# A change to a kernel

A Trainium2 kernel in raw Bass. Each change is traced through the code before it is run; then its result is given, and at the end why.

## The inputs

From the reference program:

~~~python
D_MODEL = 1024
BATCH = 1
SEQ = 512
DEPTH = 2
HEAD_DIM = 64
DIFF_HEADS = D_MODEL // (4 * HEAD_DIM)
FOX_HEADS = D_MODEL // (2 * HEAD_DIM)
DIFF_QK = DIFF_HEADS * 2 * HEAD_DIM
DIFF_V = DIFF_HEADS * 2 * HEAD_DIM
FOX_QK = FOX_HEADS * HEAD_DIM
FOX_V = FOX_HEADS * HEAD_DIM
ATTN_IN_SPLIT = (DIFF_QK, DIFF_QK, DIFF_V, FOX_QK, FOX_QK, FOX_V, FOX_HEADS)
ATTN_IN_WIDTH = sum(ATTN_IN_SPLIT)
ATTN_OUT_WIDTH = DIFF_V + FOX_V
Q_BLOCK = 128
FORGET_BIAS_INIT = 3.0
RNN_BLOCK_W = 128
RNN_WIDTH = (4 * D_MODEL // 3) // RNN_BLOCK_W * RNN_BLOCK_W
RNN_BLOCKS = RNN_WIDTH // RNN_BLOCK_W
CONV_WIDTH = 4
RG_C = 8.0
D_FF = 4 * D_MODEL
PLE_DIM = 256
N_ATTN_LAYERS = (DEPTH + 1) // 2
N_REC_LAYERS = DEPTH // 2
NORM_EPS = 1e-6
SUBLN_EPS = 1e-5
DEPTH_2 = 1
SSM_GROUP = 16
SSM_STATE = 64
SSM_WIDTH = D_MODEL // 2
SSM_GROUPS = SSM_WIDTH // SSM_GROUP
N_HEADS = D_MODEL // HEAD_DIM
N_KV = N_HEADS // 4
HPG = N_HEADS // N_KV
ATTN_WIDTH = N_HEADS * HEAD_DIM
CMP_BLOCK = 32
def setup_inputs(seed=0):
    out = dict(first_inputs(seed))
    for name, value in second_inputs(seed + 1).items():
        if name != "x":
            out[name + "_2"] = value
    return out
def setup_inputs(seed=0):
    import zlib
    import numpy as np
    out = dict(_drawn_inputs(seed))
    spreads = {}
    factors = {'ln_mix_post': 2.949,
     'ln_mlp_pre': 3.106,
     'ln_mlp_post': 3.367,
     'ple_norm': 6.43,
     'attn_b_forget': 44.76,
     'diff_lambda_k2': 2.711,
     'diff_subln': 3.734,
     'rec_conv_b': 3.539,
     'rec_bx': 8.0,
     'rec_ba': 8.0,
     'ada_b_2': 8.0,
     'norm1_g_2': 8.0,
     'ssm_lam_re_2': 64.0,
     'ssm_lam_im_2': 64.0,
     'ssm_log_dt_2': 64.0,
     'ssm_b_re_2': 64.0,
     'ssm_b_im_2': 64.0,
     'ssm_c_re_2': 64.0,
     'ssm_c_im_2': 64.0,
     'ssm_w_glu_2': 7.04,
     'nsa_cmp_pos_2': 8.0,
     'nsa_cmp_w1_2': 4.662,
     'nsa_cmp_w2_2': 3.76,
     'norm2_g_2': 8.0,
     'moe_b_group_2': 8.0,
     'moe_b_expert_2': 36.123,
     'final_g_2': 7.774}
    for name, (base, spread) in spreads.items():
        noise = np.random.default_rng([zlib.crc32(name.encode()), seed]).standard_normal(out[name].shape)
        drawn = base * np.exp(spread * noise) if base else spread * noise
        out[name] = __import__('jax').numpy.asarray(drawn.astype(out[name].dtype))
    for name, factor in factors.items():
        out[name] = (out[name] * factor).astype(out[name].dtype)
    return out
~~~

## The kernel

This version passes the check below. Parts that the changes do not touch are left out, as marked.

~~~python
from contextlib import ExitStack
import math
import concourse.bass as bass
from concourse import mybir
ALU = mybir.AluOpType
ACT = mybir.ActivationFunctionType
AX = mybir.AxisListType.X
F32 = mybir.dt.float32
I32 = mybir.dt.int32
U32 = mybir.dt.uint32
P = 128
T = 512
TT = T // P
D = 1024
KD = D // P
HD = 64
# ... lines 17 to 33 left out
NC = 32
CMP_STRIDE = 16
XT = T + 2 * CMP_STRIDE
NW = NC + 1
# ... lines 38 to 60 left out
B_Q, B_KC, B_VC, B_KS, B_VS, B_KW, B_VW, B_GATE, B_U, B_MERGE = 0, 1024, 1280, 1536, 1792, 2048, 2304, 2560, 2608, 3120
def model_kernel(nc, t, out):
    ctx = ExitStack()
    with ctx:
# ... lines 65 to 67 left out
        def sem(name):
            if name not in sems:
                sems[name] = ctx.enter_context(nc.semaphore(name))
            return sems[name]
        hT = sb("hT", [P, KD, T])
        xnT = sb("xnT", [P, KD, T])
        big = sb("big", [P, 40, T])
# ... lines 75 to 90 left out
        ebuf = work[:, 3 * T:6 * T].rearrange("p (a n) -> p a n", a=3)
        tmpA = work[:, 16 * T:18 * T].rearrange("p (a n) -> p a n", a=2)
        tmpD = work[:, 18 * T:20 * T].rearrange("p (a n) -> p a n", a=2)
# ... lines 94 to 99 left out
        rot = sb("rot", [P, T])
        selb = sb("before", [P, P])
# ... lines 102 to 119 left out
        chunk_used = sem("chunk_used")
        bank_free = [sem(f"bank_free{i}") for i in range(NB)]
        turned = sem("turned")
        def bank_of(n):
            return banks[n % NB]
        def free_bank(ins, n):
            ins.then_inc(bank_free[n % NB], 1)
        def evacuated(eng, n, i=0, per=0):
            eng.wait_ge(bank_free[n % NB], n // NB + 1 + i * (per // NB))
# ... lines 129 to 131 left out
            def link(ins, wait=True):
                n[0] += 1
                ins.then_inc(s, 1)
                if wait:
                    eng.wait_ge(s, n[0])
                return n[0]
# ... lines 138 to 146 left out
        N_DIFF, N_FIRST, N_STEP = 4, 8, 24
# ... lines 148 to 170 left out
        FZ = [pbuf[0:8, 0, :], pbuf[0:8, 1, :], pbuf[0:8, 2, :], ebuf[0:8, 0, :], ebuf[0:8, 1, :]]
        CUM = ebuf[0:8, 2, :]
# ... lines 173 to 182 left out
        for i in range(2 * KR):
            if i < KR:
                REC_X.append(n_tile)
            else:
                REC_Y.append(n_tile)
            n_tile += 1
            if 1 <= i <= KR:
                REC_G.append(n_tile)
# ... lines 191 to 203 left out
        CONE, CNEG = [small[:, P * j:P * (j + 1)].rearrange("p (q n) -> p q n", q=TT) for j in range(2)]
        GT = small2[:, 0:192].rearrange("p (q n) -> p q n", q=TT)
# ... lines 206 to 219 left out
            return work[:, 8 * T + 288 + 16 * j:8 * T + 304 + 16 * j]
        ROT_B = [work[:, (10 + j) * T:(11 + j) * T].rearrange("p (i n) -> p i n", i=NST) for j in range(2)]
        ROT_T = work[:, 12 * T:13 * T]
        CRAW = work[:, 13 * T:14 * T].rearrange("p (c u n) -> p c u n", c=2, u=4)
# ... lines 224 to 237 stand in the diff
        TURNED_STATE = [big[:, 34, :], big[:, 35, :], big[:, 39, :], tmpA[:, 0, :]]
        SSM_INPUT, SSM_DENSE, SSM_TURN = [], [], [0]
        n_tile = 4
        for i in range(NST):
            SSM_INPUT.append(n_tile)
            n_tile += 2
            if i < N_WIN2:
                SSM_DENSE.append(n_tile)
                n_tile += 1
            if i % 4 == 2 and i < 12:
# ... lines 248 to 253 stand in the diff
        HALF = T // 2
        SSM_AT = 2
        QUARTERS = 4 + 4 * 32
        N_PAIRS = 20
# ... lines 258 to 266 left out
        def weight_sums(layer, k):
            if k % 2 == 0:
                return tmpD[:, 0, :], tmpD[:, 1, :], SELF[:, 0:T]
            return SELF[:, T:2 * T], rot[:, :] if layer == 0 else work[:, 0:T], rstd[:, :]
        def ssm_weights(sp):
# ... lines 272 to 275 left out
            for e in range(2):
                sp.dma_start(LOGDT[HD * e:HD * e + HD, :], ldt[e].partition_broadcast(HD), allow_slow_non_contiguous=True).then_inc(sem("ssm_loaded"), 16)
        def loads2(sp, ct, chunk):
            for n0 in WIN1:
# ... lines 280 to 282 left out
            for half in range(2):
                sp.dma_start(W2K[:, :, half * HD:(half + 1) * HD], w2[0].rearrange("(c p) d -> p c d", p=P)).then_inc(sem("w2_loaded"), 16)
            sp.dma_start(W2V, w2[1].rearrange("(c p) d -> p c d", p=P)).then_inc(sem("w2_loaded"), 16)
            for v in range(2):
                for c in range(2):
                    for half in range(2):
                        chunk(w_chunk(W["nsa_cmp_w1_2"][v], half * 8 * P, KD, c * P, P), KD, P)
            for n0 in WIN2:
# ... lines 291 to 350 left out
        def pool2(pool, link):
# ... lines 352 to 354 left out
            link(G.memset(CNEG, 0.0))
            for m, fill in ((CONE, 0.0), (CNEG, NEG)):
                G.affine_select(out=m, in_=m, compare_op=ALU.is_ge, fill=fill, base=-31, pattern=[[P, TT], [-CMP_STRIDE, NC]],
                                channel_multiplier=1).then_inc(sem("cmp_masks"), 1)
# ... lines 359 to 375 left out
            link(G.affine_select(out=MASKB, in_=MASKB, compare_op=ALU.is_ge, fill=0.0, base=0, pattern=[[2 * HD, 4], [-HD, 8]], channel_multiplier=1))
            G.affine_select(out=MASKB, in_=MASKB, compare_op=ALU.is_ge, fill=0.0, base=HD - 1, pattern=[[-2 * HD, 4], [HD, 8]],
# ... lines 378 to 381 left out
            for v in range(2):
                for g in range(4):
                    evacuated(pool, WIN1_TILE[0] + 2 * v + g // 2)
                    pool.wait_ge(sem("window_pad"), 2)
                    src = big[HD * (g % 2):HD * (g % 2) + HD, 24 + 2 * v + g // 2, :]
                    pool.dma_start(XW[v][0:HD, g, 0:T], src).then_inc(sem("windows"), 16)
                    pool.dma_start(XW[v][HD:P, g, 0:T - 1], src[:, 1:T]).then_inc(sem("windows"), 16)
            pool.wait_ge(sem("rotations"), 1)
            for i in range(NST):
                if i >= 2:
                    pool.wait_ge(sem("s_ready"), 2 * (i - 1))
                er, ei, t1, t2 = [x.rearrange("p (a b) -> p a b", a=16) for x in (pbuf[:, i % 2, :], ebuf[:, i % 2, :], pbuf[:, 2, :], ebuf[:, 2, :])]
                ar, ai = [ROT_A[j][:, i, :].unsqueeze(2).broadcast_to([P, 16, 32]) for j in range(2)]
                br, bi = [ROT_B[j][:, i, :].unsqueeze(1).broadcast_to([P, 16, 32]) for j in range(2)]
                if i:
                    pool.wait_ge(sem("e_ready"), i)
                link(G.tensor_tensor(er, ar, br, ALU.mult), wait=False)
                link(G.tensor_tensor(t1, ai, bi, ALU.mult), wait=False)
                link(G.tensor_tensor(ei, ar, bi, ALU.mult), wait=False)
                link(G.tensor_tensor(t2, ai, br, ALU.mult))
                link(G.tensor_tensor(er, er, t1, ALU.subtract))
# ... lines 403 to 409 stand in the diff
            pool.wait_ge(sem("merged"), KD)
            for j in range(N_XB):
                G.memset(XB[j], 0.0).then_inc(sem("x_cleared"), 1)
            gate, up = [t[name][0].rearrange("e (p k) n -> (e p) (k n)", p=P) for name in ("moe_w_gate_2", "moe_w_up_2")]
# ... lines 414 to 451 left out
        def pe2(pe, ct, open_tile, take_chunk, dense_tile, norm_sum, turn4, new_xn, attention):
            norm_sum(arena(20, KD))
            before = new_xn()
            for n in range(len(WIN1)):
                dense_tile([KD], lambda k: xnT[:, k, :], before=before if n == 0 else None)
            pe.wait_ge(sem("windows"), 16 * 16)
            for v in range(2):
                for c in range(2):
                    bank = open_tile()
                    for half in range(2):
                        w = slot_view(take_chunk(), KD, P)
                        for q in range(KD):
                            jp = half * KD + q
# ... lines 465 to 474 left out
            for hh in range(4):
                for g in range(4):
                    for c in range(2):
                        ins = pe.matmul(bank[hh * NC:(hh + 1) * NC, g * HD:(g + 1) * HD], HID[:, 1, c, g * NC:(g + 1) * NC], W2V[:, c, :],
# ... lines 479 to 484 stand in the diff
                    turn4(lambda a: big[:, 28 + z, a * P:(a + 1) * P], done="z_turned")
            def state_input(i):
                uu, ii = i // 4, i % 4
                for z in range(2):
                    if ii == 0:
                        evacuated(pe, t0 + SSM_TURN[uu] + z)
                    bank = open_tile()
                    pe.matmul(bank[:, :], ZT[uu % 2][z][:, ii * P:(ii + 1) * P], big[:, uu, :], start=True, stop=True).then_inc(turned, 1)
            def state_output(i):
                uu, ii = i // 4, i % 4
                if ii == 0:
                    for z in range(2, 4):
                        evacuated(pe, t0 + SSM_TURN[uu] + z)
                    if uu >= 2:
                        pe.wait_ge(sem("y_taken"), uu - 1)
                for z in range(2):
                    pe.wait_ge(sem("s_ready"), 2 * i + z + 1)
                    for half in range(2):
                        ins = pe.matmul(banks[5 + uu % 2][:, :], ZT[uu % 2][2 + z][:, ii * P:(ii + 1) * P], TURNED_STATE[2 * z + half],
                                        start=(ii == 0 and z + half == 0), stop=(ii == 3 and z + half == 2))
# ... lines 505 to 507 left out
            for i in range(NST):
                if i < N_WIN2:
                    dense_tile([KD], lambda k: xnT[:, k, :])
                if i % 4 == 2 and i < 12:
                    turn_z(i // 4 + 1)
                if i + 1 < NST:
                    state_input(i + 1)
# ... lines 515 to 526 stand in the diff
                    b = HD * odd
                    for j in range(8):
# ... lines 529 to 537 stand in the diff
            def qk2(s, h, qi):
                j, branch = (s - N_FIRST) // 2, s % 2
                b = HD * h
                return big[b:b + HD, 8 + j, qi * P:(qi + 1) * P], big[b:b + HD, kv_slot(branch, 2 * j + h), :]
            def v2(s, h, kb):
                g = (s - N_FIRST) // 4
                return VTOK[s % 2][:, kb, g * HD:(g + 1) * HD]
# ... lines 545 to 548 left out
            pe.wait_ge(sem("ssm_out"), 4)
            for n in range(KD):
                dense_tile([KD], lambda k: xnT[:, k, :])
                dense_tile([KD], lambda k: xnT[:, k, :])
                dense_tile([KD], lambda k: big[:, 8 + k, :])
                dense_tile([4], lambda k: big[:, k, :])
            for n in range(KD):
                dense_tile([KD], lambda k: mT[:, k, :], before=(lambda k: pe.wait_ge(sem("merged"), k + 1)) if n == 0 else None)
            norm_sum(arena(24, KD))
            before = new_xn()
            before(KD - 1)
# ... lines 560 to 565 left out
            for a in range(TT):
                for half in range(2):
                    turn4(lambda k: xnT[:, 4 * half + k, a * P:(a + 1) * P], done="h_turned")
            for a in range(TT):
                for half in range(2):
                    turn4(lambda k: hT[:, 4 * half + k, a * P:(a + 1) * P], done="htok_turned")
# ... lines 572 to 638 left out
                    turn_h(s - 1)
                if s + 1 < N_SLOT:
                    turn_x(s + 1)
                if s:
                    outputs(s - 1)
# ... lines 644 to 650 stand in the diff
                    act.wait_ge(chunk_used, ct.chunk)
                    act.wait_ge(sem("position_ready"), 2 * v + c + 1)
                    windows = bank_of(ct.tile)[:, 0:4 * NW].rearrange("p (g n) -> p g n", g=4)[:, :, 0:NC]
                    act_(HID[:, v, c, :].rearrange("p (g n) -> p g n", g=4), windows, ACT.Gelu_apprx_tanh, bias=PB[:, 2 * v + c:2 * v + c + 1])\
                        .then_inc(sem("hidden_cmp"), 1)
                    ct.tile += 1
            ct.tile += 2
            t0 = ct.tile
            def copy_z(uu):
                for z in range(4):
                    act.wait_ge(sem("z_turned"), 4 * uu + z + 1)
                    n = t0 + SSM_TURN[uu] + z
                    free_bank(act_(ZT[uu % 2][z], bank_of(n)[:, :], ACT.Copy), n)
            copy_z(0)
            for i in range(NST):
                if i < N_WIN2:
# ... lines 667 to 673 stand in the diff
                    act.wait_ge(sem("y_taken"), i // 4 + 1)
                    act_(big[:, 4 + i // 4, :], tmpD[:, 0, :], ACT.Gelu_apprx_tanh).then_inc(sem("y_gelu"), 1)
            ct.tile = t0 + SSM_TILES
# ... lines 677 to 692 stand in the diff
                    b = take_tile(1)
                    if n:
                        act.wait_ge(sem("merged"), n)
                    free_bank(act_(tmpA[:, j, :], bank_of(b)[:, :], ACT.Sigmoid), b)
                ct.chunk, ct.tile = ct.chunk + 2, ct.tile + 2
            t0 = ct.tile
            squares(hT, arena(24, KD), first=lambda k: evacuated(act, t0 + k))
# ... lines 700 to 702 left out
            act_(RT[0], RT[0], ACT.Exp).then_inc(sem("router_exp"), 1)
            act.wait_ge(sem("router_shifted"), 2)
            act_(RC[4], RC[3], ACT.Exp).then_inc(sem("router_exp"), 1)
            ct.tile += 1
            for a in range(TT):
                for half in range(2):
                    act.wait_ge(sem("h_turned"), 2 * a + half + 1)
                    free_bank(act_(OTOK[:, a, half * 512:(half + 1) * 512], bank_of(ct.tile)[:, :], ACT.Copy), ct.tile)
# ... lines 711 to 714 left out
            for a in range(TT):
                for half in range(2):
                    act.wait_ge(sem("htok_turned"), 2 * a + half + 1)
                    free_bank(act_(HTOK[:, a, half * 512:(half + 1) * 512], bank_of(ct.tile)[:, :], ACT.Copy), ct.tile)
                    ct.tile += 1
                    if half:
                        for k in range(2):
                            evacuated(act, ct.tile - 1 - k)
                        act_(SSQ[:, a:a + 1], EPSC, ACT.Copy).then_inc(sem("htok_ready"), 2)
            ct.tile += 4
            def copy_x(s):
                act.wait_ge(sem("xb_turned"), s + 1)
                for half in range(2):
                    act_(XTB[s % 2][:, 4 * half:4 * half + 4, :], banks[half][:, :].rearrange("p (k n) -> p k n", k=4), ACT.Copy)\
                        .then_inc(sem("xt_ready"), 1)
            def copy_h(s):
                act.wait_ge(sem("h_turned2"), s + 1)
                act_(HTB[s % 2], banks[4][:, 0:256].rearrange("p (k n) -> p k n", k=2), ACT.Copy).then_inc(sem("ht_ready"), 1)
# ... lines 733 to 743 left out
            for q in range(TT):
# ... lines 745 to 747 left out
                act_(RSQ[:, q:q + 1], SSQ[:, q:q + 1], ACT.Sqrt, scale=1.0 / D, bias=EPSC).then_inc(sem("final_root"), 1)
# ... lines 749 to 751 left out
        RI = [ebuf[:, 2, P * j:P * (j + 1)] for j in range(2)]
        DESTF = ebuf[:, 1, 0:8]
        HI_OF, LO_OF = ebuf[:, 1, 8:16], ebuf[:, 1, 16:24]
        SLOT_F, SLOT_G = ebuf[:, 1, 24:48], ebuf[:, 1, 48:72]
        OVER_F = ebuf[:, 1, 72:88]
        EXTRA, ENDS, OFFSET, FIRST = [ebuf[:, 1, 128 + NE * j:160 + NE * j] for j in range(4)]
        REACHED = ebuf[:, 0, 0:200].rearrange("p (c h) -> p c h", c=8)
        IN_BLOCK = ebuf[:, 0, 208:400].rearrange("p (c h) -> p c h", c=8)
# ... lines 760 to 792 left out
        ADD, SUB, MUL, MIN, MAX, EQ = ALU.add, ALU.subtract, ALU.mult, ALU.min, ALU.max, ALU.is_equal
        class SsmConstants:
# ... lines 795 to 804 left out
            def angles(self):
# ... lines 806 to 820 left out
                ts(sa, th, lim, MIN, -lim, MAX)
# ... lines 822 to 824 left out
                V.tensor_scalar(ca, ca, lim, -lim, MIN, MAX).then_inc(sem("angles_ready"), 1)
            def inputs(self):
# ... lines 827 to 844 left out
                tt(u1, u1, u2, SUB)
                tt(ci, u1, den, MUL)
                def over_h(x):
                    return x.unsqueeze(2).broadcast_to([P, NST, 16])
                tb = [ROT_T[:, 256 * j:256 * j + 256].rearrange("p (i h) -> p i h", i=NST) for j in range(2)]
                for o, a, b, op in ((0, 0, 1, SUB), (1, 1, 0, ADD)):
# ... lines 851 to 853 left out
            def powers(self):
# ... lines 855 to 858 left out
                for lv in range(8):
                    tt(u1, POW[:, lv, 0, :], POW[:, lv, 0, :], MUL)
                    tt(u2, POW[:, lv, 1, :], POW[:, lv, 1, :], MUL)
                    tt(POW[:, lv + 1, 0, :], u1, u2, SUB)
                    stt(POW[:, lv + 1, 1, :], POW[:, lv, 0, :], 2.0, POW[:, lv, 1, :], MUL, MUL)
            def rotations(self, step):
# ... lines 865 to 871 left out
                pr, pi = [POW[:, first + lv, c, :].unsqueeze(2).broadcast_to([P, NST, m]) for c in range(2)]
                tt(d1, re[:, :, 0:m], pr, MUL)
                tt(d2, im[:, :, 0:m], pi, MUL)
                tt(re[:, :, m:2 * m], d1, d2, SUB)
# ... lines 876 to 880 left out
        def dve2(dve, ct, link, take_tile, take_turned, invert, apply_norm, add_to_h, copy_tiles, attention):
# ... lines 882 to 895 left out
            for to in WIN1_TO:
# ... lines 897 to 899 left out
            for v in range(2):
                for c in range(2):
                    ct.chunk += 2
                    dve.wait_ge(chunk_used, ct.chunk)
                    V.tensor_copy(PB[:, 2 * v + c:2 * v + c + 1], bank_of(ct.tile)[:, NC:NW]).then_inc(sem("position_ready"), 1)
# ... lines 905 to 907 left out
            n = take_turned()
            free_bank(V.tensor_copy(KCT[:, :], bank_of(n)[:, 0:P]), n)
            n = take_turned()
            for hh in range(4):
                ins = V.tensor_copy(VBD[hh * NC:(hh + 1) * NC, :, hh * HD:(hh + 1) * HD],
                                    bank_of(n)[hh * NC:(hh + 1) * NC, 0:256].rearrange("p (g d) -> p g d", g=4))
# ... lines 914 to 920 left out
            t4 = tmpD[:, 1, :]
            t0 = ct.tile
            def build_z(uu):
# ... lines 924 to 926 left out
                for z in range(4):
                    o = big[:, 28 + z, :]
                    if z < 2:
                        for ii in range(4):
                            ins = V.tensor_tensor(o[:, ii * P:(ii + 1) * P].rearrange("p (g h) -> p g h", g=8),
                                                  BB[:, z, 4 * uu + ii, :].unsqueeze(1).broadcast_to([P, 8, 16]),
                                                  MASKB[:, ii, :].unsqueeze(2).broadcast_to([P, 8, 16]), MUL)
                            if ii < 3:
                                link(ins, wait=False)
                    elif z == 2:
                        ins = V.tensor_tensor(o.rearrange("p (g n) -> p g n", g=8), CRAW[:, 0, uu, :].unsqueeze(1).broadcast_to([P, 8, HD]),
                                              MASKC.unsqueeze(2).broadcast_to([P, 8, HD]), MUL)
                    else:
                        tt(t1.rearrange("p (g n) -> p g n", g=8), CRAW[:, 1, uu, :].unsqueeze(1).broadcast_to([P, 8, HD]),
                           MASKC.unsqueeze(2).broadcast_to([P, 8, HD]), MUL)
                        ins = V.tensor_scalar(o, t1, -1.0, None, MUL)
                    ins.then_inc(sem("z_built"), 1)
            def state_step(i):
                dve.wait_ge(turned, ct.step("turned", 2))
                nr = t0 + SSM_INPUT[i]
                ni = nr + 1
                er, ei = pbuf[:, i % 2, :], ebuf[:, i % 2, :]
# ... lines 949 to 961 left out
                tt(t3, t3, t4, SUB)
                r = mag[:, i:i + 1].broadcast_to([P, T])
# ... lines 964 to 972 left out
            def take_y(uu):
                dve.wait_ge(sem("y_step"), 4 * uu + 4)
                if uu:
                    dve.wait_ge(sem("y_gelu"), uu)
                V.scalar_tensor_tensor(out=tmpD[:, 0, :], in0=big[:, uu, :], scalar=col("ssm_d_2", uu), in1=banks[5 + uu % 2][:, :],
# ... lines 978 to 981 left out
                if i % 4 == 1 and i < 12:
                    build_z(i // 4 + 1)
                if i % 4 == 0 and i:
                    take_y(i // 4 - 1)
# ... lines 986 to 1019 stand in the diff
            attention(N_FIRST, N_STEP, lambda s, h, width: causal[:, T - width:T], lambda s: big[:, 8 + (s - N_FIRST) // 2, :])
            for n in range(KD):
                ct.chunk, ct.tile = ct.chunk + 2, ct.tile + 2
                if n:
                    dve.wait_ge(sem("merged"), n)
                for j in range(2):
                    b = take_tile(1)
                    evacuated(dve, b - 2)
                    free_bank(V.tensor_tensor(tmpD[:, j, :], bank_of(b)[:, :], tmpA[:, j, :], MUL), b)
                    evacuated(dve, b)
                V.tensor_tensor(mT[:, n, :], tmpD[:, 0, :], tmpD[:, 1, :], ADD).then_inc(sem("merged"), 1)
# ... lines 1031 to 1038 left out
            V.tensor_tensor(G2DIAG.rearrange("p (k n) -> p k n", k=KD), ident[:, :].unsqueeze(1).broadcast_to([P, KD, P]),
                            MOD[:, 40:48].unsqueeze(2).broadcast_to([P, KD, P]), MUL).then_inc(sem("g2_diagonal"), 1)
# ... lines 1041 to 1043 left out
            n = take_turned()
            free_bank(V.tensor_tensor(LG, bank_of(n)[:, 0:144].rearrange("p (q n) -> p q n", q=TT), BR.unsqueeze(1).broadcast_to([P, TT, 36]), ADD), n)
            evacuated(dve, n)
            def one_hot(logits, n, top, out_, scratch, c):
                link(V.tensor_reduce(top, logits, AX, MAX))
                tt(scratch, logits, top.unsqueeze(2).broadcast_to([P, TT, n]), EQ)
                stt(scratch, scratch, -1000.0, RI[0][:, 0:n].unsqueeze(1).broadcast_to([P, TT, n]), MUL, ADD)
                link(V.tensor_reduce(c, scratch, AX, MIN))
                tt(out_, scratch, c.unsqueeze(2).broadcast_to([P, TT, n]), EQ)
# ... lines 1053 to 1055 left out
            V.tensor_tensor(RT[0], gl, gmax.unsqueeze(2).broadcast_to([P, TT, NG]), SUB).then_inc(sem("router_shifted"), 1)
            ts(RT[3], RT[1], -NEG, MUL, NEG, ADD)
            for q in range(TT):
                tt(RE[0][:, q, :].rearrange("p (g e) -> p g e", g=NG), el[:, q, :].rearrange("p (g e) -> p g e", g=NG),
                   RT[3][:, q, :].unsqueeze(2).broadcast_to([P, NG, NEXP_G]), ADD)
# ... lines 1061 to 1063 left out
            V.tensor_tensor(m2mm1, m2, m1, SUB).then_inc(sem("router_shifted"), 1)
            V.tensor_tensor(RE[3], RE[1], RE[2], ADD).then_inc(sem("one_hots"), 1)
            dve.wait_ge(sem("router_exp"), 2)
            link(V.tensor_reduce(gsum, RT[0], AX, ADD))
# ... lines 1068 to 1072 left out
            n = take_turned()
# ... lines 1074 to 1084 left out
            tt(OFFSET, ENDS, EXTRA, SUB)
            ts(OFFSET, OFFSET, float(CAP), MUL, float(NE * CAP - CAP), ADD)
            tt(OFFSET, OFFSET, FIRST, SUB)
            ts(RE[0], earlier, float(CAP), ALU.is_ge)
            tt(RE[0], RE[0], OFFSET.unsqueeze(1).broadcast_to([P, TT, NE]), MUL)
            free_bank(V.tensor_tensor(RE[0], earlier, RE[0], ADD), n)
            evacuated(dve, n)
            tt(RE[0], RE[0], FIRST.unsqueeze(1).broadcast_to([P, TT, NE]), ADD)
            for c in range(2):
                tt(RE[1 + c], RE[1 + c], RE[0], MUL)
                link(V.tensor_reduce(DESTF[:, TT * c:TT * (c + 1)], RE[1 + c], AX, ADD))
            tt(REACHED, DESTF.unsqueeze(2).broadcast_to([P, 8, N_SLOT + 1]), BLOCKS.unsqueeze(1).broadcast_to([P, 8, N_SLOT + 1]), ALU.is_ge)
            link(V.tensor_reduce(HI_OF, REACHED, AX, ADD))
            ts(HI_OF, HI_OF, -1.0, ADD)
            stt(LO_OF, HI_OF, -float(P), DESTF, MUL, ADD)
            tt(IN_BLOCK, REACHED[:, :, 0:N_SLOT], REACHED[:, :, 1:N_SLOT + 1], SUB)
            tt(IN_BLOCK, IN_BLOCK, TOKEN.unsqueeze(2).broadcast_to([P, 8, N_SLOT]), MUL)
            V.tensor_tensor(AT_LANE, LANES.unsqueeze(1).broadcast_to([P, 8, P]), LO_OF.unsqueeze(2).broadcast_to([P, 8, P]), EQ)\
                .then_inc(sem("lanes_ready"), 1)
            tt(PASSED, numbers[:, 0:2 * N_OVER].unsqueeze(2).broadcast_to([P, 2 * N_OVER, NE]),
               ENDS.unsqueeze(1).broadcast_to([P, 2 * N_OVER, NE]), ALU.is_ge)
            link(V.tensor_reduce(OVER_F, PASSED, AX, ADD))
# ... lines 1107 to 1109 left out
            n = take_turned()
# ... lines 1111 to 1117 left out
            for c in range(2):
                n = take_turned()
# ... lines 1120 to 1156 left out
        def _(sp):
# ... lines 1158 to 1186 left out
            for layer in range(2):
                if layer == 1:
                    for j, n in enumerate(list(range(KR, 2 * KR)) + list(range(KR))):
# ... lines 1190 to 1194 left out
                    for n in range(KD):
                        for half in range(2):
                            chunk(w_chunk(W["rec_w_out"], half * 5 * P, 5, n * P, P), 5, P)
# ... lines 1198 to 1229 left out
        def _(pool):
# ... lines 1231 to 1242 left out
            link(nc.gpsimd.iota(tmpD[:, 0, :].bitcast(I32), [[1, T]], base=-(T - P), channel_multiplier=-1))
            link(nc.gpsimd.tensor_copy(tmpD[:, 1, :], tmpD[:, 0, :].bitcast(I32)))
            for h in range(4):
                link(nc.gpsimd.tensor_scalar(ALIBI[:, h, :], tmpD[:, 1, :], 2.0 ** (-8.0 * (h + 1) / 4), None, ALU.mult))
# ... lines 1247 to 1258 left out
        def _(pe):
# ... lines 1260 to 1272 left out
            def dense_tile(kts, rhs, m=P, n=T, i=0, tiles=0, chunks=0, before=None):
                bank = open_tile(i, tiles)
                total, k = sum(kts), 0
                for kt in kts:
                    w = slot_view(take_chunk(i, chunks), kt, m)
                    for q in range(kt):
                        if before:
                            before(k)
                        ins = pe.matmul(bank[0:m, 0:n], w[:, q, :], rhs(k), start=(k == 0), stop=(k == total - 1))
                        k += 1
                    ins.then_inc(chunk_used, 1)
# ... lines 1284 to 1298 left out
            def turn4(parts, rows_=P, width=P, done="turned", i=0, tiles=0):
                bank = open_tile(i, tiles)
                for a in range(4):
                    ins = pe.transpose(bank[0:width, a * rows_:(a + 1) * rows_], parts(a), ident[0:rows_, 0:rows_])
                ins.then_inc(sem(done), 1)
# ... lines 1304 to 1333 left out
            def up_pair(layer, j, before=None):
                p = N_PAIRS * layer + j
                lo, hi = [slot_view(take_chunk(), KD, P) for h in range(2)]
                def rhs(r, kp):
                    if before and r in (0, 1):
                        before(4 * r + kp)
# ... lines 1340 to 1371 left out
            def attention(first, last, qk, v_of, prior=None):
                for b in range(NB):
                    evacuated(pe, ct.tile - 1 - (ct.tile - 1 - b) % NB)
                def scores(s, tile):
# ... lines 1376 to 1381 left out
                    for qi in SCORE_TILES[tile]:
                        width = (qi + 1) * P
                        for h in range(2):
                            q, k = qk(s, h, qi)
                            masked = N_DIFF <= s < N_FIRST
                            o = banks[4 + (n + h) % 4][:, at:at + width]
                            ins = pe.matmul(o, q, k[:, 0:width], start=True, stop=not masked, skip_group_check=True)
                            if masked:
# ... lines 1390 to 1417 left out
                def values(s):
# ... lines 1419 to 1427 left out
                    for kb in range(TT):
                        for h in range(1 if s < N_DIFF else 2):
                            v = v_of(s, h, kb)
                            m = P if s < N_DIFF else HD
                            ins = pe.matmul(o[h * HD:h * HD + m, kb * P:T], v, probs_turned(s, h, kb), start=(kb == 0 and not prior),
                                            stop=(kb == TT - 1 and last_of_output(s)), skip_group_check=True)
                    ins.then_inc(sem("att_values"), 1)
                for s in range(first, last + 2):
                    half = (turns(s - 1) - 1) // 2
                    if s < last:
                        scores(s, 0)
                        scores(s, 1)
                    if first < s <= last:
                        for i in range(half):
                            turn(s - 1, i)
                    if s < last:
                        scores(s, 2)
                    if first < s <= last:
                        for i in range(half, turns(s - 1)):
# ... lines 1447 to 1458 left out
            for k in range(KD):
                turn4(lambda a: OTOK[:, a, k * P:(k + 1) * P])
            norm_sum(arena(0, KD))
            before = new_xn()
            tile0 = ct.tile
            for j, n0 in enumerate(QKV0):
                dense_tile([KD], lambda k: xnT[:, k, :], m=width0(n0), before=before if j == 0 else None)
# ... lines 1466 to 1489 left out
            for n in range(KD):
                dense_tile([KD], lambda k: big[:, k, :], before=(lambda k: pe.wait_ge(sem("subln_done"), min(k + 1, N_DIFF))) if n == 0 else None)
            norm_sum_of_two(arena(16, KD))
            for layer in range(2):
                if layer == 1:
# ... lines 1495 to 1501 left out
                    before = new_xn()
# ... lines 1503 to 1514 left out
                    for n in range(KD):
                        dense_tile([5, 5], lambda k: big[:, k, :], before=(lambda k: pe.wait_ge(sem("rec_out"), k + 1)) if n == 0 else None)
                    norm_sum_of_two(arena(10, KD))
                norm_sum(arena(10, KD))
                before = new_xn()
# ... lines 1520 to 1543 left out
        def _(act):
            ct = Count()
            def act_(out_, in_, func, **kw):
                return nc.scalar.activation(out_, in_, func, **kw)
# ... lines 1548 to 1562 left out
            def root():
# ... lines 1564 to 1567 left out
                act_(rstd[:, :], stat[:, :], ACT.Sqrt, scale=1.0 / D, bias=EPSC).then_inc(sem("stat_read"), 1)
            def attention(first, last):
                def expo(s, j, h, qi):
# ... lines 1571 to 1573 left out
                    act_(p, p, ACT.Exp, scale=-1.0, bias=nmax[:, s % 2, c:c + 1], accum_out=rsum[:, s % 2, c:c + 1]).then_inc(sem("att_exp"), 1)
                def copy(s, i):
# ... lines 1576 to 1581 left out
                    act_(probT[:, s % 2, h, at:at + width], banks[n % 2][:, 0:width], ACT.Copy).then_inc(sem("att_copied_act"), 1)
                for s in range(first, last + 1):
                    half = (turns(s - 1) - 1) // 2
# ... lines 1585 to 1596 left out
            def first_product(p):
# ... lines 1598 to 1600 left out
                act_(P1_SUM[p % 2], product(0), ACT.Copy).then_inc(sem("first_copied"), 1)
# ... lines 1602 to 1605 left out
            act_(LEXP, LDOT, ACT.Exp).then_inc(sem("lambda_exp"), 1)
            act.wait_ge(sem("a_param_in"), 1)
            act_(LPT[1][:, 0:KR], LPT[0][:, 0:KR], ACT.Exp, scale=-1.0).then_inc(sem("a_param_exp"), 1)
# ... lines 1609 to 1614 left out
            act_(FZ[2], FZ[1], ACT.Exp, scale=-1.0).then_inc(sem("forget_exp"), 1)
# ... lines 1616 to 1623 left out
            act_(rstd[:, :], stat[:, :], ACT.Sqrt, scale=1.0 / P, bias=SEPSC).then_inc(sem("subln_root"), 1)
# ... lines 1625 to 1629 left out
            for layer in range(2):
                if layer == 1:
# ... lines 1632 to 1636 left out
                    for i in range(KR):
# ... lines 1638 to 1647 left out
                        act_(big[:, 20 + i, :], rstd[:, :], ACT.Exp, scale=C4[:, i:i + 1], bias=C4[:, i:i + 1]).then_inc(sem("gate_a_read"), 1)
                        act_(big[:, 30 + i, :], rstd[:, :], ACT.Tanh, scale=NC4[:, i:i + 1], bias=NC4[:, i:i + 1]).then_inc(sem("gate_a_read"), 1)
# ... lines 1650 to 1664 left out
                for j in range(16):
# ... lines 1666 to 1670 left out
                    if layer == 1 and j == SSM_AT:
                        act.wait_ge(sem("ssm_loaded"), 96)
                        act_(S16(0), LOGDT, ACT.Exp).then_inc(sem("dt_ready"), 1)
                        act.wait_ge(sem("rates_ready"), 1)
                        act_(S16(3), S16(1), ACT.Exp).then_inc(sem("ssm_functions"), 1)
# ... lines 1676 to 1710 left out
        def _(dve):
# ... lines 1712 to 1720 left out
            def take_turned(k=1):
                dve.wait_ge(turned, ct.step("turned"))
                ct.tile += 1
                return ct.tile - 1
# ... lines 1725 to 1896 left out
            V.tensor_reduce(LDOT[:, 1:2], small[:, 128:192], AX, ALU.add).then_inc(sem("lambda_dots"), 1)
# ... lines 1898 to 2102 left out
~~~

## The check

Each version is built for the chip and then run in the instruction-level simulator with its race detector on. The run must end, and the outputs must be finite and agree with the reference within bounds. A version can fail by a data race, a semaphore race, a deadlock, NaN or inf, wrong values, a read of memory that it has not written, or a refusal by the build. The simulator fills memory that was never written with NaN and refuses most reads of bytes that still belong to an earlier tile.

## Change 1, to the kernel above

~~~diff
--- before.py
+++ after.py
@@ -224,14 +224,16 @@
         ROT_A = [rot[:, 256 * j:256 * j + 256].rearrange("p (i n) -> p i n", i=NST) for j in range(2)]
         VTOK = [big[:, 28 + 2 * j:30 + 2 * j, :].rearrange("p a (b n) -> p (a b) n", b=2) for j in range(2)]
         PCT = big[:, 20:24, :]
-        CP = big[:, 4:8, :].rearrange("p q (h n) -> p q h n", h=16)
+        CPT = big[:, 32:36, :]
+        CP = CPT.rearrange("p q (h n) -> p q h n", h=16)
         WR = work[:, 14 * T:14 * T + 288].rearrange("p (k n) -> p k n", k=KD)
         BR = work[:, 14 * T + 288:14 * T + 324]
         LG = pbuf[:, 0, 0:144].rearrange("p (q n) -> p q n", q=TT)
-        WIN1 = [B_KC, B_KC + P, B_VC, B_VC + P, B_U, B_U + P, B_U + 2 * P, B_U + 3 * P, B_KS, B_KS + P, B_KW, B_KW + P]
-        WIN1_TO = [24, 25, 26, 27, 0, 1, 2, 3, 16, 17, 18, 19]
-        WIN2 = [B_VS, B_VS + P, B_VW, B_VW + P] + [B_Q + P * j for j in range(8)]
-        WIN2_TO = [20, 21, 22, 23] + list(range(8, 16))
+        WIN1 = [B_KC, B_KC + P, B_VC, B_VC + P, B_U, B_U + P, B_U + 2 * P, B_U + 3 * P]
+        WIN1_TO = [24, 25, 26, 27, 0, 1, 2, 3]
+        WIN2 = [B_KS, B_KS + P, B_KW, B_KW + P, B_VS, B_VS + P, B_VW, B_VW + P] + [B_Q + P * j for j in range(8)]
+        WIN2_TO = list(range(16, 24)) + list(range(8, 16))
+        FIRST_Q = 8
         N_WIN2 = len(WIN2)
         WIN1_TILE = [1 + KD + len(QKV0) + 16 + N_DIFF + KD + (2 + 2 * KD) * 2 + 2 * KR + 2 * KR + KD + 1]
         ZT = [[big[:, 24 + z, :] for z in range(4)], [work[:, a * T:(a + 1) * T] for a in (6, 12, 14, 15)]]
@@ -248,6 +250,7 @@
                 SSM_TURN.append(n_tile)
                 n_tile += 4
         SSM_TILES = n_tile
+        SSM_TILE0 = WIN1_TILE[0] + len(WIN1) + 4 + 2
         def kv_slot(branch, h):
             g, b = h // 4, h % 2
             return (16 if g % 2 == b else 24) + 2 * branch + g // 2
@@ -403,7 +406,7 @@
                 G.tensor_tensor(ei, ei, t2, ALU.add).then_inc(sem("e_ready"), 1)
             pool.wait_ge(sem("y_step"), NST)
             for j in range(4):
-                evacuated(pool, WIN1_TILE[0] + 8 + j)
+                evacuated(pool, SSM_TILE0 + SSM_DENSE[j])
                 for half in range(2):
                     pool.dma_start(big[HD * half:HD * half + HD, 24 + j, :],
                                    big[HD * (1 - half):HD * (1 - half) + HD, 16 + j, :]).then_inc(sem("swapped"), 16)
@@ -479,6 +482,7 @@
                                         start=(c == 0), stop=(c == 1))
             ins.then_inc(turned, 1)
             t0 = ct.tile
+            assert t0 == SSM_TILE0
             def turn_z(uu):
                 for z in range(4):
                     pe.wait_ge(sem("z_built"), 4 * uu + z + 1)
@@ -515,12 +519,7 @@
                 state_output(i)
             tg = ct.tile
             dense_tile([KD], lambda k: xnT[:, k, :], m=48)
-            for j in range(4):
-                turn4(lambda a: big[:, 20 + j, a * P:(a + 1) * P])
-            evacuated(pe, tg)
-            turn4(lambda a: ebuf[0:48, 0, a * P:(a + 1) * P], rows_=48)
-            for n in range(4):
-                dense_tile([4], lambda k: big[:, 4 + k, :], before=(lambda k: pe.wait_ge(sem("y_gelu"), k + 1)) if n == 0 else None)
+            evacuated(pe, t0 + SSM_DENSE[-1])
             for q in range(TT):
                 for odd in range(2):
                     bank = open_tile()
@@ -529,9 +528,15 @@
                         ins = pe.matmul(bank[:, j * NC:(j + 1) * NC], big[b:b + HD, 8 + j, q * P:(q + 1) * P],
                                         KCT[b:b + HD, (j // 2) * NC:(j // 2 + 1) * NC], start=True, stop=True)
                     ins.then_inc(turned, 1)
+            evacuated(pe, tg)
+            turn4(lambda a: ebuf[0:48, 0, a * P:(a + 1) * P], rows_=48)
+            for j in range(4):
+                turn4(lambda a: big[:, 20 + j, a * P:(a + 1) * P])
+            for n in range(4):
+                dense_tile([4], lambda k: big[:, 4 + k, :], before=(lambda k: pe.wait_ge(sem("y_gelu"), k + 1)) if n == 0 else None)
             pe.wait_ge(sem("cmp_probs"), TT)
             for g in range(4):
-                turn4(lambda a: big[:, 4 + a, g * P:(g + 1) * P])
+                turn4(lambda a: CPT[:, a, g * P:(g + 1) * P])
             for g in range(4):
                 evacuated(pe, ct.tile - 4 + g)
             pe.wait_ge(sem("swapped"), 16 * 8)
@@ -644,7 +649,7 @@
         def act2(act, ct, act_, take_tile, squares, square_tiles, root, attention):
             squares(hT, arena(20, KD), first=lambda k: act.wait_ge(sem("h_ready"), 40 + k + 1))
             root()
-            ct.chunk, ct.tile = ct.chunk + 12, ct.tile + 12
+            ct.chunk, ct.tile = ct.chunk + len(WIN1), ct.tile + len(WIN1)
             for v in range(2):
                 for c in range(2):
                     ct.chunk += 2
@@ -667,7 +672,7 @@
                     ct.chunk += 1
                     act.wait_ge(chunk_used, ct.chunk)
                     n = t0 + SSM_DENSE[i]
-                    free_bank(act_(big[:, WIN2_TO[i], :], bank_of(n)[:, :], ACT.Copy, scale=HD ** -0.5 if i >= 4 else 1.0), n)
+                    free_bank(act_(big[:, WIN2_TO[i], :], bank_of(n)[:, :], ACT.Copy, scale=HD ** -0.5 if i >= FIRST_Q else 1.0), n)
                 if i % 4 == 2 and i < 12:
                     copy_z(i // 4 + 1)
                 if i % 4 == 3:
@@ -677,16 +682,16 @@
             b = take_tile(1)
             act.wait_ge(sem("s_ready"), 2 * NST)
             free_bank(act_(ebuf[0:48, 0, :], bank_of(b)[0:48, :], ACT.Sigmoid), b)
-            ct.tile += 5
+            for q in range(TT):
+                act.wait_ge(sem("cmp_shifted"), q + 1)
+                act_(CPT[:, q, :], CPT[:, q, :], ACT.Exp).then_inc(sem("cmp_exp"), 1)
+            ct.tile += 8 + 5
             for n in range(4):
                 b = take_tile(1)
                 if n >= 2:
                     act.wait_ge(sem("ssm_out"), n - 1)
                 free_bank(act_(tmpD[:, n % 2, :], bank_of(b)[:, :], ACT.Sigmoid), b)
-            for q in range(TT):
-                act.wait_ge(sem("cmp_shifted"), q + 1)
-                act_(big[:, 4 + q, :], big[:, 4 + q, :], ACT.Exp).then_inc(sem("cmp_exp"), 1)
-            ct.tile += 8 + 4
+            ct.tile += 4
             attention(N_FIRST, N_STEP)
             for n in range(KD):
                 for j in range(2):
@@ -986,34 +991,42 @@
             take_y(3)
             ct.chunk, ct.tile = ct.chunk + N_WIN2, t0 + SSM_TILES
             ct.chunk, ct.tile = ct.chunk + 1, ct.tile + 1
+            dve.wait_ge(sem("cmp_masks"), 2)
+            cmx = rot[:, 0:64].rearrange("p (q h) -> p q h", q=TT)
+            masked = []
+            for q in range(TT):
+                for odd in range(2):
+                    n = take_turned()
+                    masked.append(n)
+                    scores = bank_of(n)[:, 0:8 * NC].rearrange("p (h n) -> p h n", h=8)
+                    free_bank(V.tensor_tensor(CP[:, q, odd:16:2], scores, CNEG[:, q, :].unsqueeze(1).broadcast_to([P, 8, NC]), ADD), n)
+            for q in range(TT):
+                evacuated(dve, masked[2 * q])
+                evacuated(dve, masked[2 * q + 1])
+                link(V.tensor_reduce(cmx[:, q, :], CP[:, q], AX, MAX))
+                V.tensor_tensor(CP[:, q], CP[:, q], cmx[:, q, :].unsqueeze(2).broadcast_to([P, 16, NC]), SUB).then_inc(sem("cmp_shifted"), 1)
+            n = take_turned()
+            free_bank(V.tensor_copy(GT, bank_of(n)[:, 0:192].rearrange("p (a n) -> p a n", a=TT)), n)
+            evacuated(dve, n)
             for j in range(4):
                 n = take_turned()
                 free_bank(V.tensor_copy(VTOK[j // 2][:, :, (j % 2) * P:(j % 2 + 1) * P], bank_of(n)[:, :].rearrange("p (a n) -> p a n", a=TT)), n)
-            n = take_turned()
-            free_bank(V.tensor_copy(GT, bank_of(n)[:, 0:192].rearrange("p (a n) -> p a n", a=TT)), n)
-            evacuated(dve, n)
-            for n in range(4):
-                ct.chunk, ct.tile = ct.chunk + 1, ct.tile + 1
-                evacuated(dve, ct.tile - 1)
-                V.tensor_tensor(big[:, n, :], big[:, 4 + n, :], tmpD[:, n % 2, :], MUL).then_inc(sem("ssm_out"), 1)
-            dve.wait_ge(sem("cmp_masks"), 2)
-            dve.wait_ge(sem("ssm_out"), 4)
-            cmx = rot[:, 0:64].rearrange("p (q h) -> p q h", q=TT)
-            for q in range(TT):
-                for odd in range(2):
-                    n = take_turned()
-                    s = bank_of(n)[:, 0:8 * NC].rearrange("p (h n) -> p h n", h=8)
-                    free_bank(V.tensor_tensor(CP[:, q, odd:16:2], s, CNEG[:, q, :].unsqueeze(1).broadcast_to([P, 8, NC]), ADD), n)
-                    evacuated(dve, n)
-                link(V.tensor_reduce(cmx[:, q, :], CP[:, q], AX, MAX))
-                V.tensor_tensor(CP[:, q], CP[:, q], cmx[:, q, :].unsqueeze(2).broadcast_to([P, 16, NC]), SUB).then_inc(sem("cmp_shifted"), 1)
-            for q in range(TT):
+            def cmp_norm(q):
                 dve.wait_ge(sem("cmp_exp"), q + 1)
                 link(V.tensor_reduce(cmx[:, q, :], CP[:, q], AX, ADD))
                 link(V.reciprocal(cmx[:, q, :], cmx[:, q, :]))
                 tt(cmx[:, q, :], cmx[:, q, :], GT[:, q, 0:16], MUL)
                 tt(CP[:, q], CP[:, q], CONE[:, q, :].unsqueeze(1).broadcast_to([P, 16, NC]), MUL)
                 V.tensor_tensor(CP[:, q], CP[:, q], cmx[:, q, :].unsqueeze(2).broadcast_to([P, 16, NC]), MUL).then_inc(sem("cmp_probs"), 1)
+            def gate_ssm(n):
+                ct.chunk, ct.tile = ct.chunk + 1, ct.tile + 1
+                evacuated(dve, ct.tile - 1)
+                V.tensor_tensor(big[:, n, :], big[:, 4 + n, :], tmpD[:, n % 2, :], MUL).then_inc(sem("ssm_out"), 1)
+            for half in range(2):
+                for j in range(2):
+                    cmp_norm(2 * half + j)
+                for j in range(2):
+                    gate_ssm(2 * half + j)
             for g in range(4):
                 n = take_turned()
                 free_bank(V.tensor_copy(PCT[:, g, :], bank_of(n)[:, :]), n)
~~~

### Trace

1. Hunks in order.
- `CP` moves from `big[:, 4:8, :]` to `CPT = big[:, 32:36, :]`. The KS and KW projections move from `WIN1` (12 to 8 entries) to the head of `WIN2` (12 to 16), with `FIRST_Q = 8`.
- `SSM_TILE0` is new.
- Pool's swap waits on `SSM_TILE0 + SSM_DENSE[j]`.
- PE gains an assert. Its order after the state loop is now gate, 8 scores, gate turn, 4 V turns, 4 GLU tiles, 4 `CPT` turns.
- Act uses `len(WIN1)`, `FIRST_Q`, and does the `Exp` before the GLU sigmoids.
- DVE is reordered to match; it drops `dve.wait_ge(sem("ssm_out"), 4)` and interleaves `cmp_norm` with `gate_ssm`.

2. Weight mapping. `WIN2` entries 0..3 are B_KS, B_KS+P, B_KW, B_KW+P, and `WIN2_TO = list(range(16, 24)) + list(range(8, 16))` sends them to 16..19. Entries 4..7 (V) go to 20..23 and 8..15 (Q) to 8..15. `kv_slot` expects 16 + 2*branch + g//2, which agrees. The scale test `i >= FIRST_Q` scales only Q. The SP loops run over `WIN1` and `WIN2` themselves, and PE consumes chunks in that order.

3. Tile counts. NST is 16, since 256 columns are split into 16 x 16. Before: 12 WIN1 tiles, and 4 + 32 + 12 + 12 = 60 SSM tiles. After: 8, and 4 + 32 + 16 + 12 = 64. Both total 72, so the gate tile and, past the reordered tail, every tile from the `CPT` turns on keep their bank and count. For the assert, PE opens 8 dense tiles, 4 window tiles and 2 more (Act's `ct.tile += 2`), giving `WIN1_TILE[0] + len(WIN1) + 4 + 2`. It holds.

4. State loop with the new dense tiles. SSM-relative numbers: i=0 has inputs 4,5 and dense 6; i=1 has inputs 7,8 and dense 9; i=2 has inputs 10,11, dense 12 and turns 13..16. At the end, i=14 has inputs 58,59 and dense 60, and i=15 has inputs 61,62 and dense 63. PE issues dense i, then any turn, then `state_input(i + 1)`, matching the table.
Can dense 12..15 close a cycle with Act's `y_taken` wait? At i=11 Act frees dense 11, then waits for `y_taken` 3. DVE's `take_y(2)` needs `y_step` 12, which comes from outputs through `state_output(11)`, issued before dense 12. At i=15 Act frees dense 15 before waiting for `y_taken` 4. No cycle; the shape is that of i=3 then i=4.

5. Pool's swap. It reads `big[..., 16 + j, :]`, now written by Act's copy with `free_bank(..., n)`, n = t0 + `SSM_DENSE[i]`. Pool waits for that tile's count: same number, same bank. Destination `big` 24..27 is `ZT[0]`, last read by PE in the uu=2 outputs; `pool.wait_ge(sem("y_step"), NST)` covers it.

6. Do the scores read Q before Act stored it? Q for j=7 is dense 63. `evacuated(pe, t0 + SSM_DENSE[-1])` waits for it. Earlier dense tiles are covered by bank reuse in `open_tile`, whose body is left out. ScalarE's queue, per the Trainium skill's queue-depth material, is strict FIFO, so Act's earlier copies were issued ahead of the last one; bank reuse covers the first seven Q tiles.

7. `CPT` overlaps `TURNED_STATE`, which includes `big[:, 34, :]` and `big[:, 35, :]`. Is PE still reading those in `state_output(15)` when DVE writes `CP[:, 2]`? DVE runs `take_y(3)` first, which waits `y_step` at 16, and each score tile's `turned` is posted by a matmul issued later. The Trainium skill's TensorE page states that matmuls start and end in program order, so the reads are over. Rows 32 and 33 have no printed owner: `VTOK` and the z builds use 28..31. The placement of `VBD`, `KCT` and `BB` is in lines left out, so no claim is made on them.

8. DVE masking. Tiles 65..72 (SSM-relative) are taken in q, odd order, as PE opens them. Each add writes `CP[:, q, odd:16:2]` and frees its bank. The reductions come later, after `evacuated(dve, masked[2 * q])` and `masked[2 * q + 1]`. Could the count be met by another tile's increment? A later tile in the bank is filled only after PE waited for the earlier free, so the increments are ordered; a higher count also includes the wanted one. `link` on the max reduction makes `cmx` ready for the subtraction. `CNEG` is covered by `cmp_masks` 2. `cmx` sits in `rot`, whose rotations Pool finished reading for the last `e_ready`, and the final states depend on it.

9. Gate path. Act waits `s_ready` 32, then writes `ebuf[0:48, 0, :]` and frees `tg` = 64. PE's `evacuated(pe, tg)` stands directly before the gate turn, now tile 73. No printed writer touches `ebuf` between. DVE copies to `GT` and waits `evacuated(dve, n)` before `cmp_norm` reads it. V turns are 74..77, into `big` 28..31, whose z turns are long done.

10. Counts per engine afterwards. Act: gate tile 64, then `ct.tile += 8 + 5` reaches 78, GLU 78..81, then 4 more. DVE: 8 + 1 + 4 turned tiles reach 78, four `gate_ssm` tiles, then four turned tiles 82..85. PE agrees.

11. Waits in the reordered tail.
- Act finishes four `Exp` on `cmp_shifted` 1..4, which DVE posts before waiting for anything on `cmp_exp`.
- GLU n=0,1: no `ssm_out` wait. DVE does `cmp_norm(0)`, `cmp_norm(1)`, then `gate_ssm(0)` on tile 78 and posts `ssm_out` 1.
- Act n=2 waits `ssm_out` 1 before overwriting `tmpD[:, 0]`, n=3 waits 2. `gate_ssm(2)`, `gate_ssm(3)` follow those frees.
- PE waits `cmp_probs` 4, posted before `gate_ssm(2)`, and opens tile 82 after 78 is freed.
Each wait has its producer ahead; no cycle.

12. The removed `ssm_out` wait on DVE protected `big` 4..7, since old `CP` overwrote what `gate_ssm` and the GLU matmuls read. `CP` is elsewhere now, so that hazard is gone. PE's own `pe.wait_ge(sem("ssm_out"), 4)` still guards the reads of `big` 0..3. Later DVE writes under the name `tmpD` come after a whole attention pass with cross-engine waits.

13. `cmp_norm` chain: reduce, reciprocal and the two `tt` products are written in dependency order; the first two are linked, and `tt` is the chained helper whose body is left out. The last product posts `cmp_probs`. PE reads `CPT[:, a, g * P:(g + 1) * P]`, the same layout as before, and DVE writes `PCT` (20..23) after the V turns of those rows were taken.

14. Weighing. No printed line gives a fault. The riskiest new access is the `CP` write over `big` 34 and 35, closed by `take_y(3)`'s `y_step` wait and the `turned` increment of a later matmul. What remains is an unseen tenant of `big` 32..33. The forecast is a pass.

Verdict before the run: it passes the check (chance of passing: 80 in 100).

### Result

The version passed the check. It also gave the right result on a Trainium2 chip.

## Why change 1 passed

A near version failed with a data race:

~~~text
RaceCondition: Single-core race (core 0)
READ(big) without proper synchronization with prior op WRITE(big) which is Activation instruction #407, but this READ is only synchronized with Activation instructions through #406.
Prior Instruction I-11057 : ACT Activation wait:S[chunk_used]>=261 out=[dt.float32@big_set+7680:[[20480, 128], [1, 512]]] in=[dt.float32@bank0_set:[[512, 128], [1, 512]], 0, 0.125, 0] func=ActivationFunctionType.Copy  update:S[bank_free0]++1
[cut]
~~~

From that version to this one:

~~~diff
--- before.py
+++ after.py
@@ -520,4 +520,5 @@
             tg = ct.tile
             dense_tile([KD], lambda k: xnT[:, k, :], m=48)
+            evacuated(pe, t0 + SSM_DENSE[-1])
             for q in range(TT):
                 for odd in range(2):
~~~

The delicate place is the first score tile. Its matmul for j=7 reads `big[b:b + HD, 8 + j, ...]`, row 15, which Act fills with the last Q tile under `free_bank(..., n)`, n = t0 + 63. This version has `evacuated(pe, t0 + SSM_DENSE[-1])` ahead of the score loop, so PE waits for that copy.

The near version differs only by that line. Its message names the unprotected write: offset 7680 = 15 x 512 is row 15, scale 0.125 is `HD ** -0.5`, and it updates `bank_free0`. The reader is cut; a score matmul on PE is likely. Being ordered only through #406 fits tile 60, the previous dense tile, being freed for gate tile 64 if four banks rotate; NB is not printed.

In the kernel before the change, four V turns, the gate turn and four GLU tiles stood between the gate tile and the scores. The last Q tile was then dense 51, at i = 11, so if four banks rotate the state tiles 52 to 59 behind it already reused its bank; the later tiles and the `y_gelu` waits, whose fourth increment Act issues after the last Q copy, covered row 15 again. Change 1 lengthens `WIN2` to 16 entries, which puts the last Q copy at i = 15, and moves the scores up to directly behind the gate tile; the two together removed that cover.

The rule is the message's: a read must be synchronized with the write it uses. The new wait supplies this in the code.

The trace in hindsight. The forecast was right. Step 6 decided it, quoting the wait on the last Q tile. Step 7 is false in "Rows 32 and 33 have no printed owner": `act_(big[:, 30 + i, :], ...)` over KR = 10 writes rows 30 to 39 in the recurrent layer. That use is earlier, so the verdict stands, and the pass settles the doubt of step 14 about those rows for the simulator; the chip run gave the right result. The recounts hold: 60 and 64 SSM tiles, both 72 with WIN1; dense 63, gate 64, scores 65 to 72, GLU 78 to 81. Step 6 rested on `open_tile`, left out, for the first seven Q tiles, and step 11 assumed four banks.

To carry over. When a consumer is moved up, or its last producer moved down, past tiles whose bank reuse or waits ordered the two, check that a wait still covers the last producer's copy of the data it reads, not only the earlier ones.
